# A change to a kernel

A Trainium2 kernel in raw Bass. Each change is traced through the code before it is run; then its result is given, and at the end why.

## The inputs

From the reference program:

~~~python
D_MODEL = 1024
BATCH = 1
SEQ = 256
DEPTH = 2
HEAD_DIM = 64
RET_DIM = D_MODEL // 4
RET_HEADS = RET_DIM // HEAD_DIM
RET_CHUNK = 128
SSD_DIM = D_MODEL // 2
SSD_HEADS = SSD_DIM // HEAD_DIM
SSD_GROUPS = 2
SSD_STATE = 64
SSD_CONV = 4
SSD_CHUNK = 128
SSD_CONV_DIM = SSD_DIM + 2 * SSD_GROUPS * SSD_STATE
SWA_DIM = D_MODEL // 4
SWA_HEADS = SWA_DIM // HEAD_DIM
SWA_KV_HEADS = 2
SWA_KV_DIM = SWA_KV_HEADS * HEAD_DIM
WINDOW = 128
REL_BUCKETS = 32
REL_MAX_DIST = WINDOW
MIX_DIM = RET_DIM + SSD_DIM + SWA_DIM
IN_SIZES = (RET_DIM, RET_DIM, RET_DIM, RET_DIM,
            SSD_DIM, SSD_CONV_DIM, SSD_HEADS,
            SWA_DIM, SWA_KV_DIM, SWA_KV_DIM)
IN_DIM = sum(IN_SIZES)
D_FF = 2816
N_EXPERTS = 8
TOP_K = 2
D_FF_EXPERT = 3584
N_DENSE = (DEPTH + 1) // 2
N_MOE = DEPTH // 2
DEEPNORM_ALPHA = (2 * DEPTH) ** 0.25
DEEPNORM_BETA = (8 * DEPTH) ** -0.25
LN_EPS = 1e-5
CHUNK = 64
N_MEM = 256
MLSTM_HEADS = 4
MLSTM_WIDTH = D_MODEL
QKV_BLOCK = 4
MLSTM_CONV = 4
def setup_inputs(seed=0):
    out = dict(first_inputs(seed))
    for name, value in second_inputs(seed + 1).items():
        if name != "x":
            out[name + "_2"] = value
    return out
def setup_inputs(seed=0):
    import zlib
    import numpy as np
    out = dict(_drawn_inputs(seed))
    spreads = {}
    factors = {'conv_b': 3.517,
     'ssd_norm_w': 2.783,
     'sinks': 7.304,
     'router_b': 4.965,
     'ml_conv_b_2': 3.308,
     'ml_norm_g_2': 6.043,
     'ml_skip_2': 8.0,
     'cv_ln_g_2': 4.883,
     'cv_ln_b_2': 5.718,
     'cv_b_pw_2': 3.518,
     'norm_x_2': 8.0,
     'norm_mem_2': 8.0,
     'norm_ffn_2': 2.706,
     'ffn_b_up_2': 2.691,
     'ffn_dw_b_2': 2.776,
     'final_norm_2': 2.786}
    for name, (base, spread) in spreads.items():
        noise = np.random.default_rng([zlib.crc32(name.encode()), seed]).standard_normal(out[name].shape)
        drawn = base * np.exp(spread * noise) if base else spread * noise
        out[name] = __import__('jax').numpy.asarray(drawn.astype(out[name].dtype))
    for name, factor in factors.items():
        out[name] = (out[name] * factor).astype(out[name].dtype)
    return out
~~~

## The kernel

This version passes the check below. Parts that the changes do not touch are left out, as marked.

~~~python
import math
import numpy as np
import concourse.bass as bass
from concourse import mybir
from contextlib import ExitStack
F32 = mybir.dt.float32
F32R = mybir.dt.float32r
I32 = mybir.dt.int32
ACT = mybir.ActivationFunctionType
ALU = mybir.AluOpType
AX = mybir.AxisListType.X
AP = bass.AP
# ... lines 13 to 21 left out
NRAW = 4
# ... lines 23 to 59 left out
    for nm, r, key in (("b_ada", 48, "b_ada"), ("conv_b", 6, "conv_b"), ("ssd_norm", 4, "ssd_norm_w")):
# ... lines 61 to 65 left out
    for nm, r, key in (("norm_mix", 8, "norm_mix_2"), ("b_in", 48, "b_in_2"), ("ml_conv_b", 8, "ml_conv_b_2"),
                       ("ml_norm_g", 8, "ml_norm_g_2"), ("ml_skip", 8, "ml_skip_2"), ("cv_dw_b", 8, "cv_dw_b_2"),
                       ("cv_ln_g", 8, "cv_ln_g_2"), ("cv_ln_b", 8, "cv_ln_b_2"), ("cv_b_pw", 8, "cv_b_pw_2"),
                       ("norm_x", 8, "norm_x_2"), ("norm_mem", 8, "norm_mem_2"), ("norm_ffn", 8, "norm_ffn_2"),
                       ("ffn_b_up", 44, "ffn_b_up_2"), ("ffn_dw_b", 44, "ffn_dw_b_2")):
        rows.append((two(nm), r, A[key].rearrange("l (r q) -> (l r) q", q=128)))
    for nm, r, key in (("ml_conv_w", 32, "ml_conv_w_2"), ("cv_dw_w", 248, "cv_dw_w_2"), ("ffn_dw_w", 132, "ffn_dw_w_2")):
        rows.append((two(nm), r, A[key].rearrange("l k (r q) -> (l k r) q", q=128)))
    return rows
def u_fm(w, n0, n1, key):
    return [(key, w[:, n:min(n + 256, n1)].rearrange("(c p) n -> p c n", p=128)) for n in range(n0, n1, 256)]
def u_tm(w, k0, k1, key):
    return [(key, w[128 * k:128 * (k + 2), :].rearrange("(c p) n -> p c n", p=128)) for k in range(k0, k1, 2)]
def u_blk(w, n0, n1, key, kc=4):
# ... lines 80 to 94 left out
def u_moe(wg, wu, wd):
    out = []
    for n in range(7 * NEXP + 1):
        x, b = n // 7, n % 7
        if x < NEXP:
            out += u_blk(wg[x], 512 * b, 512 * b + 512, f"moe{x}g") + u_blk(wu[x], 512 * b, 512 * b + 512, f"moe{x}u")
        if n > 0:
# ... lines 102 to 108 stand in the diff
        out += u_fm(w, 2304, 2312, f"in{l}dt") + u_fm(w, 1536, 2304, f"in{l}x") + u_fm(w, 2312, 2568, f"in{l}q")
        out += u_fm(w, 2568, 2696, f"in{l}k") + u_fm(w, 2696, 2824, f"in{l}v")
        for j in range(3):
            out += u_blk(w, 512 * j, 512 * j + 512, f"in{l}r{j}")
        out += u_tm(A["w_out"][l], 0, 8, f"out{l}")
# ... lines 114 to 136 stand in the diff
    def __init__(self, sem, unit=1):
        self.sem, self.unit, self.n, self.total, self.at = sem, unit, 0, 0, {}
    def up(self, *step):
        self.n += self.unit
        self.total = max(self.total, self.n)
        if step:
            assert self.at.setdefault(step, self.n) == self.n, step
        return self.sem, self.unit
# ... lines 145 to 148 left out
    def all(self):
        return self.sem, max(self.total, 1)
# ... lines 151 to 161 left out
def emit_program(nc, ctx, A, out):
    signals = []
    def sig(name, unit=1):
        signals.append(Signal(ctx.enter_context(nc.semaphore(name)), unit))
        return signals[-1]
# ... lines 167 to 181 left out
    PS = ctx.enter_context(nc.psum_tensor("PS", [128, 8, 512], F32))
# ... lines 183 to 188 left out
    def ar(off, *shape):
        n = int(np.prod(shape))
        assert off + n <= ARENA, (off, shape)
        a = AR[:, off:off + n]
        if len(shape) == 2:
            a = a.rearrange("p (a b) -> p a b", a=shape[0])
        if len(shape) == 3:
            a = a.rearrange("p (a b c) -> p a b c", a=shape[0], b=shape[1])
        return a
# ... lines 198 to 215 left out
    SMT = sm(256)
    HSC, HSH = sm(8), sm(8)
    FLAG = sm(1).bitcast(I32)
# ... lines 219 to 226 stand in the diff
    hi, lo, used = sig("hi"), sig("lo"), sig("used")
    pe_fm, act_fm, dve_fm, act_ev, pe_tm = sig("pe_fm"), sig("act_fm"), sig("dve_fm"), sig("act_ev"), sig("pe_tm")
    pe_front, act_front, dve_front = sig("pe_front"), sig("act_front"), sig("dve_front")
    pe_ada, dve_ada = sig("pe_ada"), sig("dve_ada")
    pe_mix, act_mix, dve_mix, pool_mix = sig("pe_mix"), sig("act_mix"), sig("dve_mix"), sig("pool_mix")
    pe_res, act_res, dve_res = sig("pe_res"), sig("act_res"), sig("dve_res")
    act_ffn, dve_ffn = sig("act_ffn"), sig("dve_ffn")
    pe_moe, act_moe, dve_moe = sig("pe_moe"), sig("act_moe"), sig("dve_moe")
    pe_two, act_two, dve_two, pool_two = sig("pe_two"), sig("act_two"), sig("dve_two"), sig("pool_two")
# ... lines 236 to 264 left out
    def pcol(name, i=0):
        o = pc_at[name] + i
        return PC[:, o:o + 1]
    def pcols(name, n, i=0):
        o = pc_at[name] + i
# ... lines 270 to 280 stand in the diff
    ring, slot_of, before, held = [0, 1], [], [], {}
    EARLY = {CH["in0dt"][0]: NRAW + 3, CH["in0x"][2]: NRAW + 4, CH["in0q"][0]: NRAW + 5}
    EARLY_AT = {NRAW + 3: 1536, NRAW + 4: 13602, NRAW + 5: 6144}
# ... lines 284 to 291 stand in the diff
            slot_of.append(EARLY[i])
        else:
            slot_of.append(ring[0])
# ... lines 295 to 301 stand in the diff
        if slot_of[i] < NRAW:
            return RAW[:, slot_of[i], 0:size(i)]
        o = EARLY_AT[slot_of[i]] if i in EARLY else 2048 * (slot_of[i] - NRAW)
        return AR[:, o:o + size(i)]
    def hi_of(i):
        return HI[:, nth[i] % NH, 0:size(i)].rearrange("p (c n) -> p c n", c=plan[i][1].shape[1])
    def lo_of(i):
        return LO[:, nth[i] % NH, 0:size(i)].rearrange("p (c n) -> p c n", c=plan[i][1].shape[1])
# ... lines 310 to 322 stand in the diff
            *raw[slot_of[i]].up(i))
    def split_hi(a):
        n = cursor["hi"]
        cursor["hi"] += 1
        if n < len(halved):
            i = halved[n]
            a.wait_ge(*raw[slot_of[i]](i))
            if n >= NH:
                a.wait_ge(*used(halved[n - NH]))
            a.activation(HI[:, n % NH, 0:size(i)], raw_at(i), ACT.Copy).then_inc(*hi.up(i))
    def split_lo(v):
        m = cursor["lo"]
        cursor["lo"] += 1
        if m < len(halved):
            i = halved[m]
            n = size(i)
            v.wait_ge(*hi(i))
            v.tensor_tensor(LO[:, m % NH, 0:n], raw_at(i), HI[:, m % NH, 0:n].bitcast(F32), ALU.subtract).then_inc(
                *lo.up(i))
# ... lines 342 to 371 left out
    def pe_gemm_fm(t, key, H, L, banks, ready):
        for j, i in enumerate(CH[key]):
            b, nbs = banks[j % len(banks)], max(1, plan[i][1].shape[2] // 128)
            t.wait_ge(*lo(i))
            if j >= len(banks):
                t.wait_ge(*act_ev(key, j - len(banks)))
# ... lines 378 to 386 left out
            z.then_inc(*used.up(i))
    def pe_gemm_tm(t, key, H, L, banks, ready, between=None):
        for j, i in enumerate(CH[key]):
            if between:
                between(j)
            t.wait_ge(*lo(i))
            t.wait_ge(*ready(j))
            mm_down(t, i, lambda c: H[:, 2 * j + c, :], lambda c: L[:, 2 * j + c, :], banks, j == 0, j == 3,
                    key).then_inc(*used.up(i))
# ... lines 396 to 411 left out
    def pe_to_fm(t, tag, src, banks, half=None, order=(0, 1, 2, 3), ready=None):
        for n, cp in enumerate(order):
            b = banks[cp % len(banks)]
            if n >= len(banks):
                t.wait_ge(*dve_fm(tag, "lo", order[n - len(banks)]))
            if half and cp % 2 == 0:
                t.wait_ge(*half(cp // 2))
            if ready:
                t.wait_ge(*ready(cp))
            turn(t, [(PS[:, b, 256 * ci + 128 * tt:256 * ci + 128 * tt + 128],
                      src[:, tt, 128 * (2 * cp + ci):128 * (2 * cp + ci) + 128])
                     for ci in range(2) for tt in range(2)]).then_inc(*pe_fm.up(tag, cp))
    def fm_bank(banks, cp, ci):
        return PS[:, banks[cp % len(banks)], 256 * ci:256 * ci + 256]
    def act_fm_scaled(a, tag, banks, H, scale, order=(0, 1, 2, 3)):
# ... lines 427 to 432 left out
    def dve_fm_scaled(v, tag, banks, H, L, scale, order=(0, 1, 2, 3)):
# ... lines 434 to 443 left out
    def act_fm_biased(a, tag, banks, func, scale, bias, cols=XF):
# ... lines 445 to 450 left out
    def dve_fm_biased(v, tag, H, L, cols=XF):
# ... lines 452 to 475 left out
        a.activation(tt, tt, ACT.Exp, scale=-1.0).then_inc(*sa.up(*step, "exp"))
# ... lines 477 to 506 left out
    ADA, ADA_OF = [], []
    for blocks, cols, slots, accs in (([(0, 0)], 2048, [ar(8192 + 2048 * i, 2048) for i in range(4)], [ar(2304, 2048)]),
                                      ([(0, 1), (0, 2)], 1024, [RAW[:, 2, 0:1024], RAW[:, 2, 1024:2048]], [RAW[:, 3, :]]),
                                      ([(1, 0), (1, 1), (1, 2)], 2048, [ar(8192, 2048), ar(10240, 2048)],
                                       [ar(12288, 2048), ar(14336, 2048)])):
# ... lines 512 to 521 left out
    def ada_load(s, m):
        l, b, k, c0, cols, sl, slot, acc, prev, _ = ADA[m]
# ... lines 524 to 529 left out
    def ada_step(v, m):
        l, b, k, c0, cols, sl, slot, acc, _, acc_user = ADA[m]
# ... lines 532 to 641 left out
        a.activation(COS, ang, ACT.Sin, scale=0.5).then_inc(*act_front.up("cos"))
# ... lines 643 to 748 left out
        for nb in range(2):
# ... lines 750 to 772 left out
    XD = ar(14626, 2, 512)
# ... lines 774 to 783 left out
    mx, ng, den, ek = [SMT[:, 128 + 8 * i:136 + 8 * i] for i in range(4)]
    def halves(a):
        return a.rearrange("p (t h) -> p t h", t=2)
    def pe_mixer1(t, l):
# ... lines 788 to 923 left out
        for k in range(2):
            for h in range(8):
                xv = lambda j: XD[:, j, 64 * h:64 * h + 64]
# ... lines 927 to 952 left out
    def act_mixer1(a, l):
# ... lines 954 to 1053 left out
        for k in range(2):
            a.wait_ge(*dve_mix("gated", l, k))
            for g in range(2):
                z = a.activation(SQR[:, k, 256 * g:256 * g + 256], XS[:, k, 256 * g:256 * g + 256], ACT.Square,
                                 scale=1.0 / 16, accum_out=m4[:, 2 * k + g:2 * k + g + 1])
# ... lines 1059 to 1071 left out
    def dve_mixer1(v, l):
# ... lines 1073 to 1250 left out
        for k in range(2):
            v.wait_ge(*pe_mix("y", l, k))
            v.tensor_tensor(XS[:, k, :], PS[:, 4 + k, :], XS[:, k, :], ALU.add).then_inc(*dve_mix.up())
            v.wait_ge(*act_ev(f"in{l}r2", k))
# ... lines 1255 to 1269 left out
        if l == 1:
            v.wait_ge(*pe_res("rows", "scale", 1))
# ... lines 1272 to 1289 left out
    def pe_ffn(t, key, tag, free_g, free_u, done, before_end):
        n = 0
        for p in range(N_PAIRS + 1):
            if p < N_PAIRS:
                for half, nm in ((0, "g"), (1, "u")):
                    i, b = CH[key + nm][p], (p % 2) * 2 + half
                    t.wait_ge(*lo(i))
                    if p > 1:
                        t.wait_ge(*(free_u(p - 2) if half else free_g(p - 2)))
                    if p + half == 0:
                        for q in range(4):
                            t.wait_ge(*dve_fm(tag, "lo", q))
# ... lines 1302 to 1304 left out
                    mm_fm(t, i, b, X1H, X1L, 1, range(8)).then_inc(*used.up(i))
                    done(n, p)
                    n += 1
            for q in downs(p):
                i = CH[key + "d"][q]
                t.wait_ge(*lo(i))
                t.wait_ge(*dve_ffn(key, "lo", q))
                if q == N_PAIRS - 1:
                    before_end()
                mm_down(t, i, lambda c: RH3[:, q % 3, c, :], lambda c: RL3[:, q % 3, c, :], [4, 5, 6, 7], q == 0,
                        q == N_PAIRS - 1, key + "d").then_inc(*used.up(i))
                done(n, p)
                n += 1
    def act_hidden(a, key, p, src):
        a.wait_ge(*dve_ffn(key, "hid", p))
        if p > 2:
            a.wait_ge(*used(CH[key + "d"][p - 3]))
        a.activation(RH3[:, p % 3].rearrange("p c n -> p (c n)"), src, ACT.Copy).then_inc(*act_ffn.up(key, "hi", p))
    def dve_hidden(v, key, p, src):
        v.wait_ge(*act_ffn(key, "hi", p))
        v.tensor_tensor(RL3[:, p % 3].rearrange("p c n -> p (c n)"), src,
                        RH3[:, p % 3].rearrange("p c n -> p (c n)").bitcast(F32), ALU.subtract).then_inc(
            *dve_ffn.up(key, "lo", p))
    def ada_of(n):
# ... lines 1329 to 1335 stand in the diff
            s.dma_start(MEM[:, k, :], A["mem_2"][0, 128 * k:128 * k + 128, :]).then_inc(*mem_in.up(k))
    def act_memory_squares(a):
        act_squares(a, MEM, lambda k, ns: MSQ[:, k, ns], lambda q: mem_in(1), "mem")
    def dve_memory(v):
        v.wait_ge(*pool_rs("rms", "mem"))
        dve_scale(v, MEM, MEM, RSM, "mem")
    def pe_memory(t):
        t.wait_ge(*dve_two("normed", 1, "mem"))
        t.wait_ge(*act_res("rows", (0, 1), 1))
        for cp in range(4):
            if cp > 1:
                t.wait_ge(*act_front("late", (1, 2)[cp - 2]))
            turn(t, [(PS[:, MEM_BANKS[cp], 256 * ci + 128 * tt:256 * ci + 128 * tt + 128],
                      MEM[:, tt, 128 * (2 * cp + ci):128 * (2 * cp + ci) + 128])
                     for ci in range(2) for tt in range(2)]).then_inc(*pe_fm.up("mem", cp))
    def act_memory(a):
        for cp in range(4):
            a.wait_ge(*pe_fm("mem", cp))
            a.activation(MT[:, 2 * cp:2 * cp + 2, :], PS[:, MEM_BANKS[cp], :].rearrange("p (c n) -> p c n", c=2),
# ... lines 1355 to 1369 stand in the diff
                t.wait_ge(*dve_ffn("ffn", "hid", p - 1))
# ... lines 1371 to 1376 left out
        pe_to_fm(t, ("f", 0), X, [2, 3], lambda nb: dve_res("z", 0, 0, nb))
        pe_ffn(t, "ffn", ("f", 0), lambda p: act_ffn("ffn", "silu", p) if p not in (2, 5) else dve_ada("mod", 3 + p // 3),
               lambda p: dve_ffn("ffn", "hid", p), done, before_end)
    def act_ffn1(a):
# ... lines 1381 to 1383 left out
        for p in range(N_PAIRS):
            split_hi(a)
            split_hi(a)
            a.wait_ge(*used(CH["ffng"][p]))
# ... lines 1388 to 1401 left out
    def dve_ffn1(v):
# ... lines 1403 to 1408 left out
        def hidden(p):
            v.wait_ge(*act_ffn("ffn", "silu", p))
            v.wait_ge(*used(CH["ffnu"][p]))
# ... lines 1412 to 1447 left out
    GL = X1L[:, :, :].rearrange("p a b -> p (a b)").rearrange("p (s c n) -> p s c n", s=2, c=8)
# ... lines 1449 to 1455 stand in the diff
            turn(t, [(PS[:, cp, 256 * ci + 128 * tt:256 * ci + 128 * tt + 128],
# ... lines 1457 to 1459 left out
        t.wait_ge(*misc.all())
# ... lines 1461 to 1471 left out
    def act_router(a):
        a.wait_ge(*dve_res("combined", 1, 0))
        for cp in range(4):
            a.wait_ge(*pe_moe("xf", cp))
            for ci in range(2):
                c = 2 * cp + ci
                z = a.activation(XF[:, c, :], PS[:, cp, 256 * ci:256 * ci + 256], ACT.Identity, bias=HSH[:, c:c + 1],
                                 scale=HSC[:, c:c + 1])
# ... lines 1480 to 1482 left out
    def dve_router(v):
# ... lines 1484 to 1499 left out
        mine, other = view(LGT, [8, 2], [1, 8], [0, 8]), view(LGT, [8, 2], [0, 8], [1, 8])
        low = view(CST[:, C_LOW:C_LOW + 64], [0, 2], [8, 8], [1, 8])
        v.tensor_tensor(CMP, other, mine, ALU.is_gt)
        v.tensor_tensor(CM2, other, mine, ALU.is_equal).then_inc(*dve_moe.up())
# ... lines 1504 to 1613 left out
    def pe_moe_program(t):
# ... lines 1615 to 1618 left out
        for n in range(7 * NEXP + 1):
            x, b = n // 7, n % 7
            for q, nm in ((0, "g"), (1, "u")) if x < NEXP else ():
                bk = 2 * q + n % 2
                for k in range(2):
                    i = CH[f"moe{x}{nm}"][2 * b + k]
                    t.wait_ge(*lo(i))
# ... lines 1626 to 1633 left out
                    z.then_inc(*used.up(i))
# ... lines 1635 to 1641 left out
    def pe_down(t, n):
        x, b = n // 7, n % 7
        for half in range(2):
            i = CH[f"moe{x}d"][2 * b + half]
            t.wait_ge(*lo(i))
# ... lines 1647 to 1656 left out
            z.then_inc(*used.up(i))
# ... lines 1658 to 1663 left out
    def act_hidden_moe(a, n):
        a.wait_ge(*pe_moe("hid", n))
        if n > 2:
            a.wait_ge(*used(CH[f"moe{(n - 3) // 7}d"][2 * ((n - 3) % 7) + 1]))
        a.activation(RHm[:, n % 3], PS[:, 4, :].rearrange("p (c n) -> p c n", c=4), ACT.Copy).then_inc(
            *act_moe.up("hid", n))
    def dve_hidden_moe(v, n):
        v.wait_ge(*act_moe("hid", n))
# ... lines 1672 to 1678 stand in the diff
        act_turn(a, 0)
        for n in range(7 * NEXP + 1):
# ... lines 1681 to 1685 left out
            if x < NEXP:
                split_hi(a)
                a.wait_ge(*used(CH[f"moe{x}g"][2 * b + 1]))
# ... lines 1689 to 1693 left out
                split_hi(a)
# ... lines 1695 to 1701 stand in the diff
        for k in range(2):
# ... lines 1703 to 1707 left out
        for n in range(7 * NEXP + 1):
# ... lines 1709 to 1713 left out
            if x < NEXP:
# ... lines 1715 to 1719 left out
                v.wait_ge(*used(CH[f"moe{x}u"][2 * b + 1]))
# ... lines 1721 to 1730 left out
    def dve_y(v, x):
        if x > 1:
            v.wait_ge(*pe_moe("scatter", x - 2, 3))
        for nb in range(2):
            ns = slice(512 * nb, 512 * nb + 512)
            v.wait_ge(*(pe_moe("lastdown") if (x, nb) == (7, 0) else used(CH[f"moe{x}d"][13])))
            z = v.tensor_tensor(YE[:, x % 2, ns], PS[:, 5 + nb, :], GB2[:, ns], ALU.mult)
        z.then_inc(*dve_moe.up("y", x))
# ... lines 1739 to 1744 stand in the diff
                dve_scatter(v, 7, 2 * k + nb)
                v.wait_ge(*dve_moe("scatter", 7, 2 * k + nb))
# ... lines 1747 to 1751 left out
            v.wait_ge(*gains(1, 1, 1))
# ... lines 1753 to 1772 left out
    def sp_rest(s):
# ... lines 1774 to 1787 left out
        s.wait_ge(*dve_rest("scatter", 7, 3))
# ... lines 1789 to 1854 left out
    def dve_rest_body(v):
        for x in range(NEXP):
# ... lines 1857 to 1865 left out
            for q in range(4):
                k, ns = q // 2, slice(512 * (q % 2), 512 * (q % 2) + 512)
                v.wait_ge(*pe_rest("scatter", x, q))
                v.tensor_tensor(X[:, k, ns], X[:, k, ns], PS[:, 7, :], ALU.add).then_inc(
                    *dve_rest.up("scatter", x, q))
        v.wait_ge(*dve_rest("scatter", 7, 3))
# ... lines 1872 to 1892 left out
    MF = ar(12552, 8, 256)
    KT, VM = ar(4336, 8, 256), ar(6408, 2, 1024)
    YM, GT = SZ2, ar(8456, 8, 256)
    UT = ar(14600, 2, 1024)
# ... lines 1897 to 1903 left out
    def act_small(a):
        for l in range(2):
            a.dma_start(WG[:, l], A["ml_w_gate_2"][l].rearrange("(c p) n -> p c n", p=128)).then_inc(*small_in.up())
            for j, nm in enumerate(("ml_wq_2", "ml_wk_2", "ml_wv_2")):
                a.dma_start(WB[:, 3 * l + j, :].rearrange("p (c d) -> p c d", d=4),
                            A[nm][l].rearrange("(c n) k d -> (n k) c d", n=32)).then_inc(*small_in.up())
# ... lines 1910 to 1921 left out
        for nb in range(2):
# ... lines 1923 to 1929 left out
    def fm_places(l):
        order = [(f"in2{l}m", j) for j in range(4)]
# ... lines 1932 to 1939 stand in the diff
        ready = lambda tag: lambda q: dve_fm((tag, l), "lo", q)
        places = fm_places(l)
        def chunk(key, j, H, L, first=None, middle=None):
            i, (b, prev) = CH[key][j], places[key, j]
            t.wait_ge(*lo(i))
            if prev:
                t.wait_ge(*act_ev(*prev))
# ... lines 1947 to 1954 left out
            mm_fm(t, i, b, H, L, 1, range(8)).then_inc(*used.up(i))
        def values_rows(q):
            k, hf = q // 2, q % 2
            if q == 0:
                t.wait_ge(*dve_two("bd", 2, l))
                t.wait_ge(*act_ev(f"in2{l}m", 3))
# ... lines 1961 to 1965 left out
            z.then_inc(*pe_two.up("vt", q, l))
        def product(j, cp, src, off, earlier):
# ... lines 1968 to 1973 left out
            z.then_inc(*pe_two.up("qkv", j, cp, l))
        def gates(j, part, first, last):
            for k in range(2):
                for n, c in enumerate(part):
                    src = (QF, KF, VF)[j]
# ... lines 1979 to 1984 stand in the diff
        chunk(f"in2{l}a", 0, X1H, X1L)
# ... lines 1986 to 2017 left out
        for h in range(4):
# ... lines 2019 to 2025 left out
            z.then_inc(*pe_two.up("scores", h, l))
# ... lines 2027 to 2030 left out
        t.matmul(PS[:, 2, 8:16], tri, SPF[:, 8:16], start=False, stop=True).then_inc(*pe_two.up("cumsum", l))
# ... lines 2032 to 2035 left out
        def highest(hs):
            for h in hs:
                if h == 2:
                    t.wait_ge(*dve_two("norm", l))
                t.matmul(PS[:, 3 - h // 2, 256 * (h % 2):256 * (h % 2) + 256], view(ident[0:4, h:h + 1], [0, 128]), MR,
                         start=True, stop=True).then_inc(*pe_two.up("maxall", h, l))
# ... lines 2042 to 2047 left out
        def values():
# ... lines 2049 to 2053 left out
            z.then_inc(*pe_two.up("den", l))
            for h in range(4):
# ... lines 2056 to 2058 left out
                t.matmul(PS[:, SB[h], 256:512], EE[:, h, 256:384], val(1), start=False, stop=True).then_inc(
                    *pe_two.up("values", h, l))
        chunk(f"in2{l}z", 3, X1H, X1L, middle=values)
# ... lines 2062 to 2064 left out
        t.wait_ge(*act_two("den", l))
        t.wait_ge(*dve_two("heads", l))
# ... lines 2067 to 2081 stand in the diff
            w = raw_at(i).rearrange("p (c n) -> p c n", c=8)
            for k in range(2):
                for c in range(8):
                    z = t.matmul(PS[:, b, 256 * k:256 * k + 256], MF[:, c, 128 * k:128 * k + 128], w[:, c, :],
                                 start=(c == 0), stop=(c == 7))
            z.then_inc(*used.up(i))
        t.wait_ge(*act_two("memory", l))
        keys(0)
# ... lines 2090 to 2096 stand in the diff
            t.wait_ge(*dve_two("tap", 2 * cp, 30, l))
            t.wait_ge(*dve_two("tap", 2 * cp + 1, 30, l))
# ... lines 2099 to 2111 stand in the diff
        pe_gemm_tm(t, f"out2{l}", X1H, X1L, [4, 5, 6, 7], lambda j: dve_two("mergedlo", j, l))
        rows_of_values(2, 2)
        pe_to_fm(t, ("nx", l), XN, [4, 5, 6, 7], lambda nb: dve_two("normed", nb, "x", l))
# ... lines 2115 to 2120 stand in the diff
                    z = t.matmul(PS[:, 4 + h, 256 * k:256 * k + 256], QTx[:, c, 128 * k:128 * k + 128], KT[:, c, :],
                                 start=(c == 2 * h), stop=(c == 2 * h + 1))
            z.then_inc(*pe_two.up("xs", h, l))
        rows_of_values(3, 0)
        for h in range(4):
# ... lines 2126 to 2129 left out
            turn(t, [(PS[:, b, 256 * n_ + 128 * k:256 * n_ + 128 * k + 128],
                      P4[:, h, 256 * k + 128 * n_:256 * k + 128 * n_ + 128])
                     for n_ in range(2) for k in range(2)]).then_inc(*pe_two.up("xpt", h, l))
        for h in range(4):
            t.wait_ge(*act_two("xpt", h, l))
            t.wait_ge(*act_ev(f"xv{l}", h))
# ... lines 2136 to 2138 left out
                                 VM[:, n_, 256 * h + 128 * dc:256 * h + 128 * dc + 128], PTx[:, h, 256 * n_:256 * n_ + 256],
                                 start=(n_ == 0), stop=(n_ == 1))
# ... lines 2141 to 2146 stand in the diff
               lambda n, p: None, lambda: None)
    def xn(k, ns):
        return XN[:, k, ns]
    def act_layer2(a, l):
        places = fm_places(l)
        def ev_bias(key, j, dst, func, name, off, pad=0):
            a.wait_ge(*used(CH[key][j]))
# ... lines 2154 to 2157 left out
            z.then_inc(*act_ev.up(key, j))
        def ev_copy(key, j, dst, bank):
            a.wait_ge(*used(CH[key][j]))
            a.activation(dst[:, 2 * j:2 * j + 2, :], PS[:, bank, :].rearrange("p (c n) -> p c n", c=2),
                         ACT.Copy).then_inc(*act_ev.up(key, j))
        def ev_vt(q):
            a.wait_ge(*pe_two("vt", q, l))
            a.activation(VT[:, q // 2, 512 * (q % 2):512 * (q % 2) + 512], PS[:, 4 + q % 2, :], ACT.Copy).then_inc(
                *act_two.up("vt", q, l))
        def ev_qkv(j, cp, dst):
            a.wait_ge(*pe_two("qkv", j, cp, l))
# ... lines 2169 to 2178 left out
        def first_taps(j):
            a.wait_ge(*dve_two("glu", j, l))
            for c in (2 * j, 2 * j + 1):
# ... lines 2182 to 2191 stand in the diff
            a.wait_ge(*act_ev(f"in2{l}m", j))
            for c in (2 * j, 2 * j + 1):
                z = a.activation(XC[:, c, :], XM[:, c, 0:256], ACT.Identity, bias=pcol(f"ml_conv_b{l}", c),
                                 scale=pcol(f"ml_conv_w{l}", c))
# ... lines 2196 to 2199 left out
        ev_vt(0)
        ev_vt(1)
        first_taps(0)
        ev_a(1)
        ev_qkv(2, 0, VF[:, 0:2, :])
        ev_qkv(2, 1, VF[:, 2:4, :])
        ev_g(1)
        ev_vt(2)
# ... lines 2208 to 2212 left out
        a.wait_ge(*pe_two("gates", 2, 3, l))
# ... lines 2214 to 2223 left out
        for cp in range(4):
# ... lines 2225 to 2230 stand in the diff
        a.wait_ge(*dve_two("norm", l))
# ... lines 2232 to 2237 left out
        a.wait_ge(*pe_two("den", l))
# ... lines 2239 to 2241 left out
        for c in range(8):
            z = a.activation(XC[:, c, :], XC[:, c, :], ACT.Copy, scale=pcol(f"ml_skip{l}", c))
        z.then_inc(*act_two.up("skip", l))
        def ev_values(j, bank):
            a.wait_ge(*used(CH[f"xv{l}"][j]))
            a.activation(VM[:, :, 256 * j:256 * j + 256], PS[:, bank, :].rearrange("p (k n) -> p k n", k=2),
                         ACT.Copy).then_inc(*act_ev.up(f"xv{l}", j))
# ... lines 2249 to 2255 stand in the diff
        ev_bias(f"in2{l}s", 3, GS, ACT.Sigmoid, f"b_in{l}", 32)
        split_hi(a)
        ev_copy(f"xk{l}", 0, KT, places[f"xk{l}", 0][0])
# ... lines 2259 to 2268 stand in the diff
            a.activation(UT[:, :, 256 * cp:256 * cp + 256], PS[:, FOUR[cp], :].rearrange("p (t n) -> p t n", t=2),
                         ACT.Copy).then_inc(*act_two.up("ut", cp, l))
# ... lines 2271 to 2284 stand in the diff
            a.activation(X1H[:, 2 * j:2 * j + 2, :], YM[:, 2 * j:2 * j + 2, :], ACT.Copy).then_inc(
# ... lines 2286 to 2290 left out
        act_fm_scaled(a, ("nx", l), [4, 5, 6, 7], X1H, lambda c: pcol(f"norm_x{l}", c))
        ev_values(2, 2)
# ... lines 2293 to 2303 left out
        ev_values(3, 0)
        for h in range(4):
            a.wait_ge(*pe_two("xpt", h, l))
            a.activation(PTx[:, h, :], PS[:, 2 + h % 2, :], ACT.Copy).then_inc(*act_two.up("xpt", h, l))
        for h in range(4):
            a.wait_ge(*pe_two("xo", h, l))
            a.activation(X2H[:, 2 * h:2 * h + 2, :], PS[:, 4 + h, :].rearrange("p (c n) -> p c n", c=2),
# ... lines 2311 to 2317 stand in the diff
        a.wait_ge(*pool_two("ffnpad", l))
        for p in range(N_PAIRS):
            for q, nm in ((0, "g"), (1, "u")):
                a.wait_ge(*used(CH[key + nm][p]))
# ... lines 2322 to 2337 left out
    def dve_layer2(v, l):
# ... lines 2339 to 2359 left out
        def glu(j):
            v.wait_ge(*act_ev(f"in2{l}g", j))
# ... lines 2362 to 2366 left out
        v.wait_ge(*small_in.all())
# ... lines 2368 to 2426 left out
        for h in range(4):
            v.wait_ge(*pe_two("scores", h, l))
# ... lines 2429 to 2440 left out
        for h in range(4):
            v.wait_ge(*pe_two("values", h, l))
# ... lines 2443 to 2466 left out
        v.wait_ge(*act_ev(f"in2{l}z", 3))
# ... lines 2468 to 2484 left out
        def gate_ym(j):
            v.wait_ge(*act_ev(f"mld{l}", j))
# ... lines 2487 to 2498 left out
        gate_ym(3)
# ... lines 2500 to 2505 stand in the diff
                z = v.bn_stats(STT[:, k, 6 * i:6 * i + 6], UT[:, k, 512 * i:512 * i + 512])
# ... lines 2507 to 2513 left out
        v.wait_ge(*pool_rs("ut", l))
# ... lines 2515 to 2522 stand in the diff
            o, ym = YC[:, 2 * j:2 * j + 2, :], YM[:, 2 * j:2 * j + 2, :]
            v.wait_ge(*act_ev(f"in2{l}t", 3))
            v.wait_ge(*act_ev(f"cvp{l}", j))
# ... lines 2526 to 2545 left out
        def highest(h):
            v.wait_ge(*pe_two("xs", h, l))
# ... lines 2548 to 2578 left out
        key = f"ff2{l}"
# ... lines 2580 to 2666 left out
    def gpsimd_program(g):
# ... lines 2668 to 2670 left out
        for l in range(2):
            g.wait_ge(*dve_fm(("h", l), "lo", 3))
# ... lines 2673 to 2681 left out
    def gpsimd_program2(g):
        pool_last_norm(g)
        for l in range(2):
            pool_rms(g, "mix", l)
            g.wait_ge(*dve_fm(("n1", l), "lo", 3))
# ... lines 2687 to 2691 left out
            pool_rsqrt(g, RS, MV[:, :, 1], LN_EPS, "ut", l)
            pool_rms(g, "x", l)
            pool_rms(g, "ffn", l)
            g.wait_ge(*dve_fm(("nf", l), "lo", 3))
# ... lines 2696 to 2698 left out
                  14: (11, 12), 15: (13, 14), 16: (15,)}
# ... lines 2700 to 2710 stand in the diff
                ada_load(s, ADA1 + 1)
# ... lines 2712 to 2731 left out
    def sync_program2(s):
        sp_stream(s, moe_last + 6, len(plan))
        s.wait_ge(*dve_two("attx", 3, 1))
        s.dma_start(FN, AP(A["final_norm_2"].tensor, A["final_norm_2"].offset, [[0, 128], [1, D]])).then_inc(*fin_in.up())
        for k in range(2):
            s.wait_ge(*dve_two("done", k, 1))
            s.dma_start(out[0, 128 * k:128 * k + 128, :], XN[:, k, :]).then_inc(*stored.up())
        s.wait_ge(*stored.all())
# ... lines 2740 to 2792 left out
    arrays, A = {}, {}
# ... lines 2794 to 2796 left out
        A[name] = nc.dram_tensor(f"in_{name}_dram", a.shape, mybir.dt.from_np(a.dtype), kind="ExternalInput").ap()
# ... lines 2798 to 2804 left out
~~~

## The check

Each version is built for the chip and then run in the instruction-level simulator with its race detector on. The run must end, and the outputs must be finite and agree with the reference within bounds. A version can fail by a data race, a semaphore race, a deadlock, NaN or inf, wrong values, a read of memory that it has not written, or a refusal by the build. The simulator fills memory that was never written with NaN and refuses most reads of bytes that still belong to an earlier tile.

## Change 1, to the kernel above

~~~diff
--- before.py
+++ after.py
@@ -102,7 +102,11 @@
             x, b = (n - 1) // 7, (n - 1) % 7
             out += u_tm(wd[x], 4 * b, 4 * b + 4, f"moe{x}d")
     return out
-def stream_plan(A):
+EARLY_KEYS = ((0, 1), (0, 2), (0, 3), (1, 2), (1, 3))
+def stream_plan(A, mem):
+    def early(n):
+        l, j = EARLY_KEYS[n]
+        return u_fm(A["xa_wk_2"][l], 256 * j, 256 * j + 256, "ek")
     out = []
     for l in range(2):
         w = A["w_in"][l]
@@ -114,23 +118,30 @@
         if l == 0:
             out += u_ffn(A["ffn_w_gate"][0], A["ffn_w_up"][0], A["ffn_w_down"][0], 0, "ffn")
         else:
+            out += [("mf", mem)] + early(0)
             out += u_moe(A["expert_w_gate"][0], A["expert_w_up"][0], A["expert_w_down"][0])
     for l in range(2):
         w = A["w_in_2"][l]
-        out += u_fm(w, 0, 1024, f"in2{l}m")
+        if l == 0:
+            out += u_fm(w, 0, 256, "in20m") + [("mf", mem)] + early(1) + early(2) + u_fm(w, 256, 1024, "in20m")
+        else:
+            out += early(4) + u_fm(w, 0, 1024, "in21m")
         for n in range(0, 1024, 256):
             out += u_fm(w, 2048 + n, 2304 + n, f"in2{l}a") + u_fm(w, 3072 + n, 3328 + n, f"in2{l}g")
         out += u_fm(w, 1024, 2048, f"in2{l}z") + u_fm(w, 4096, 5120, f"in2{l}s")
         wk, wv = A["xa_wk_2"][l], A["xa_wv_2"][l]
         out += u_fm(wk, 0, 256, f"xk{l}") + u_fm(A["ml_w_down_2"][l], 0, 1024, f"mld{l}")
-        out += u_fm(wk, 256, 512, f"xk{l}") + u_fm(w, 5120, 6144, f"in2{l}t")
-        out += u_fm(wk, 512, 1024, f"xk{l}") + u_fm(wv, 0, 512, f"xv{l}")
+        if l == 1:
+            out += u_fm(wk, 256, 512, "xk1")
+        out += u_fm(w, 5120, 6144, f"in2{l}t") + u_fm(wv, 0, 512, f"xv{l}")
         out += u_fm(A["cv_w_pw_2"][l], 0, 1024, f"cvp{l}")
         out += u_tm(A["w_out_2"][l], 0, 8, f"out2{l}")
         out += u_fm(wv, 512, 768, f"xv{l}")
         out += u_fm(A["xa_wq_2"][l], 0, 1024, f"xq{l}")
         out += u_fm(wv, 768, 1024, f"xv{l}")
         out += u_tm(A["xa_wo_2"][l], 0, 8, f"xo{l}")
+        if l == 0:
+            out += early(3)
         out += u_ffn(A["ffn_w_up_2"][l], A["ffn_w_up_2"][l], A["ffn_w_down_2"][l], D_FF, f"ff2{l}")
     return out
 class Signal:
@@ -219,8 +230,8 @@
     cst0, cst, hot, xin, small = sig("cst0", 16), sig("cst", 16), sig("hot", 16), sig("xin", 16), sig("small", 16)
     par0, par, par_late = sig("par0", 16), sig("par", 16), sig("par_late", 16)
     misc, bias_out, bias_in = sig("misc", 16), sig("bias_out", 16), sig("bias_in", 16)
-    gains, mem_in, mem_out, mf_in, small_in, fin_in, stored = (
-        sig("gains", 16), sig("mem_in", 16), sig("mem_out", 16), sig("mf_in", 16), sig("small_in", 16), sig("fin_in", 16),
+    gains, mem_in, mem_out, mf_in, keys_out, keys_in, small_in, fin_in, stored = (
+        sig("gains", 16), sig("mem_in", 16), sig("mem_out", 16), sig("mf_in", 16), sig("keys_out", 16), sig("keys_in", 16), sig("small_in", 16), sig("fin_in", 16),
         sig("stored", 16))
     raw = [sig(f"raw{i}", 16) for i in range(NRAW + 6)]
     ada_in = [sig(f"ada{i}", 16) for i in range(6)]
@@ -270,11 +281,13 @@
         return PC[:, o:o + n]
     def modc(l, part, c):
         return MOD[:, l, 8 * part + c:8 * part + c + 1]
-    plan = stream_plan(A)
+    mem_cols, early_cols = nc.dram_tensor("scr_mem", [128, 2048], F32), nc.dram_tensor("scr_keys", [5, 128, 512], F32)
+    plan = stream_plan(A, mem_cols[:].rearrange("p (c n) -> p c n", c=8))
     CH = {}
     for i, u in enumerate(plan):
         CH.setdefault(u[0], []).append(i)
-    whole = {i for l in range(2) for key in (f"xk{l}", f"xv{l}") for i in CH[key]}
+    whole = {i for key in ("xk0", "xv0", "xk1", "xv1", "ek", "mf") for i in CH[key]}
+    last_use = {CH["mf"][0]: CH["ek"][0], CH["mf"][1]: CH["ek"][2]}
     halved = [i for i in range(len(plan)) if i not in whole]
     nth = {i: n for n, i in enumerate(halved)}
     moe_first, moe_last = CH["moe0g"][0], CH["moe7d"][-1]
@@ -284,8 +297,8 @@
     for i in range(len(plan)):
         if i == CH["ffng"][0]:
             ring += [2, 3]
-        if i == moe_first:
-            ring += [NRAW, NRAW + 1, NRAW + 2]
+        if i == moe_first + 4:
+            ring = [NRAW, NRAW + 1, NRAW + 2] + ring
         if i == moe_last + 1:
             ring = [r for r in ring if r < NRAW]
         if i in EARLY:
@@ -295,7 +308,6 @@
             ring.append(ring.pop(0))
         before.append(held.get(slot_of[i]))
         held[slot_of[i]] = i
-    extra_first = min(i for i in range(len(plan)) if slot_of[i] >= NRAW and i not in EARLY)
     def size(i):
         return plan[i][1].shape[1] * plan[i][1].shape[2]
     def raw_at(i):
@@ -310,13 +322,15 @@
     cursor = {"hi": 0, "lo": 0}
     def load(s, i):
         if before[i] is not None:
-            s.wait_ge(*(used if before[i] in whole else lo)(before[i]))
+            s.wait_ge(*(used if before[i] in whole else lo)(last_use.get(before[i], before[i])))
         elif slot_of[i] in (2, 3):
             s.wait_ge(*dve_ada("step", ADA1 - 1))
             s.wait_ge(*pe_ada("sum", 2))
         elif slot_of[i] == NRAW + 4:
             s.wait_ge(*dve_ada("step", 7))
-        elif slot_of[i] == NRAW:
+        if i == CH["mf"][0]:
+            s.wait_ge(*mem_out.all())
+        if slot_of[i] == NRAW and before[i] is None:
             s.wait_ge(*dve_moe("selected"))
             s.wait_ge(*pe_moe("ranked"))
         s.dma_start(raw_at(i).rearrange("p (c n) -> p c n", c=plan[i][1].shape[1]), plan[i][1]).then_inc(
@@ -1329,7 +1343,6 @@
         return ADA1 + n - (n > 8) - (n > 17) - (n > 26)
     MEM, MSQ, MT = ar(8192, 2, 1024), ar(10240, 2, 1024), ar(13602, 8, 256)
     MEM_BANKS = (0, 1, 3, 2)
-    mem_cols = nc.dram_tensor("scr_mem", [128, 2048], F32)
     def sp_memory(s):
         s.wait_ge(*dve_ada("step", len(ADA) - 1))
         for k in range(2):
@@ -1355,15 +1368,42 @@
                          ACT.Copy).then_inc(*act_fm.up("mem", cp))
         a.wait_ge(*act_fm("mem", 3))
         a.dma_start(mem_cols[:], MT.rearrange("p c n -> p (c n)")).then_inc(*mem_out.up())
-    def sp_memory_cols(s, l):
-        s.wait_ge(*mem_out.all())
-        s.wait_ge(*pe_two("scores", 3, l))
-        s.dma_start(MF.rearrange("p c n -> p (c n)"), mem_cols[:]).then_inc(*mf_in.up(l))
-    def act_memory_cols(a, l):
-        a.wait_ge(*mf_in(l))
+    def sp_memory_cols(s, tag, free):
+        s.wait_ge(*free)
+        s.dma_start(MF.rearrange("p c n -> p (c n)"), mem_cols[:]).then_inc(*mf_in.up(tag))
+    def act_memory_cols(a, tag, l, arrived, cols):
+        a.wait_ge(*arrived)
         for c in range(8):
-            z = a.activation(MF[:, c, :], MF[:, c, :], ACT.Copy, scale=pcol(f"norm_mem{l}", c))
-        z.then_inc(*act_two.up("memory", l))
+            z = a.activation(cols[:, c, :], cols[:, c, :], ACT.Copy, scale=pcol(f"norm_mem{l}", c))
+        z.then_inc(*act_two.up("memory", tag))
+    def raw_cols(i):
+        return raw_at(i).rearrange("p (c n) -> p c n", c=8)
+    def pe_keys(t, i, cols, bank):
+        t.wait_ge(*raw[slot_of[i]](i))
+        w = raw_cols(i)
+        for nb in range(2):
+            for c in range(8):
+                z = t.matmul(PS[:, bank, 256 * nb:256 * nb + 256], w[:, c, 128 * nb:128 * nb + 128], cols[:, c, :],
+                             start=(c == 0), stop=(c == 7))
+        z.then_inc(*used.up(i))
+    EARLY_ROOM = [ar(o, 512) for o in (16128, 11528, 12040, 11528, 12040)]
+    def act_early(a, n, bank):
+        a.wait_ge(*used(CH["ek"][n]))
+        if n == 3:
+            a.wait_ge(*keys_out(2))
+        a.activation(EARLY_ROOM[n], PS[:, bank, :], ACT.Copy).then_inc(*act_ev.up("ek", n))
+    def act_early_out(a, n):
+        a.wait_ge(*act_ev("ek", n))
+        if n:
+            a.wait_ge(*keys_out(n - 1))
+        a.dma_start(early_cols[n], EARLY_ROOM[n]).then_inc(*keys_out.up(n))
+    def sp_early_keys(s, l):
+        mine = [n for n in range(5) if EARLY_KEYS[n][0] == l]
+        s.wait_ge(*pe_two("values", 3, l))
+        s.wait_ge(*keys_out(mine[-1]))
+        for n in mine:
+            j = EARLY_KEYS[n][1]
+            s.dma_start(KT[:, 2 * j:2 * j + 2, :].rearrange("p c n -> p (c n)"), early_cols[n]).then_inc(*keys_in.up(n))
     def pe_ffn1(t):
         def done(n, p):
             if n in (9, 18, 28):
@@ -1449,7 +1489,10 @@
     RHm = X2H[:, :, :].rearrange("p a b -> p (a b)").rearrange("p (s c n) -> p s c n", s=4, c=4)
     RLm = X2L[:, :, :].rearrange("p a b -> p (a b)").rearrange("p (s c n) -> p s c n", s=4, c=4)
     def pe_router(t):
+        t.wait_ge(*act_two("memory", "router"))
+        pe_keys(t, CH["ek"][0], raw_cols(CH["mf"][0]), 3)
         t.wait_ge(*act_res("rows", "gate", 1))
+        t.wait_ge(*act_ev("ek", 0))
         for cp in range(4):
             if cp % 2 == 0:
                 t.wait_ge(*dve_res("z", 1, 0, cp // 2))
@@ -1672,7 +1715,10 @@
         v.tensor_tensor(RLm[:, n % 3], PS[:, 4, :].rearrange("p (c n) -> p c n", c=4), RHm[:, n % 3].bitcast(F32),
                         ALU.subtract).then_inc(*dve_moe.up("hidlo", n))
     def act_moe_program(a):
+        act_memory_cols(a, "router", 0, raw[slot_of[CH["mf"][0]]](CH["mf"][0]), raw_cols(CH["mf"][0]))
+        act_early(a, 0, 3)
         act_router(a)
+        act_early_out(a, 0)
         split_hi(a)
         act_gather(a, 0, 0)
         act_gather(a, 0, 1)
@@ -1695,7 +1741,9 @@
                 act_between(a, x, b, "u")
             if n > 0:
                 split_hi(a)
+            if 0 < n < 56:
                 split_hi(a)
+        act_memory_cols(a, "experts", 0, raw[slot_of[CH["mf"][1]]](CH["mf"][1]), raw_cols(CH["mf"][1]))
     def dve_moe_program(v):
         dve_router(v)
         dve_select(v, 0)
@@ -1739,6 +1787,10 @@
     def pe_last_scatter(t):
         for q in range(4):
             pe_scatter(t, 7, q)
+        t.wait_ge(*act_two("memory", "experts"))
+        pe_keys(t, CH["ek"][1], raw_cols(CH["mf"][1]), 4)
+        t.wait_ge(*dve_moe("scatter", 7, 2))
+        pe_keys(t, CH["ek"][2], raw_cols(CH["mf"][1]), 2)
     def dve_last_norm(v):
         for k in range(2):
             for nb in range(2):
@@ -1932,8 +1984,8 @@
         order += [(f"in2{l}{nm}", j) for j in range(4) for nm in "ag"]
         order += [(f"in2{l}z", j) for j in range(4)] + [(f"in2{l}s", j) for j in range(4)]
         order += [(f"xk{l}", 0)] + [(f"mld{l}", j) for j in range(4)]
-        order += [(f"xk{l}", 1)] + [(f"in2{l}t", j) for j in range(4)]
-        order += [(f"xk{l}", 2), (f"xk{l}", 3), (f"xv{l}", 0), (f"xv{l}", 1)] + [(f"cvp{l}", j) for j in range(4)]
+        order += ([(f"xk{l}", 1)] if l else []) + [(f"in2{l}t", j) for j in range(4)]
+        order += [(f"xv{l}", 0), (f"xv{l}", 1)] + [(f"cvp{l}", j) for j in range(4)]
         return {at: (n % 2, order[n - 2] if n > 1 else None) for n, at in enumerate(order)}
     FOUR = [2, 3, 4, 5]
     def pe_layer2(t, l):
@@ -1979,6 +2031,10 @@
                     z = t.matmul(PS[:, 6 + k, 0:8], src[:, c % 4 if j == 2 else c, 128 * k:128 * k + 128],
                                  WG[:, l, 8 * j + c, :], start=first and n == 0, stop=last and n == len(part) - 1)
             z.then_inc(*pe_two.up("gates", j, part[-1], l))
+        if l == 0:
+            t.wait_ge(*act_ev("ek", 1))
+        else:
+            pe_keys(t, CH["ek"][4], MF, 2)
         pe_to_fm(t, ("n1", l), XN, [4, 5, 6, 7], lambda nb: dve_two("normed", nb, "mix", l))
         for j in range(4):
             chunk(f"in2{l}m", j, X1H, X1L, first=ready("n1") if j == 0 else None)
@@ -2067,15 +2123,9 @@
         pe_to_fm(t, ("ht", l), HT, FOUR)
         chunk(f"in2{l}s", 3, X1H, X1L)
         def keys(j):
-            i, (b, prev) = CH[f"xk{l}"][j], places[f"xk{l}", j]
-            t.wait_ge(*raw[slot_of[i]](i))
+            b, prev = places[f"xk{l}", j]
             t.wait_ge(*act_ev(*prev))
-            w = raw_at(i).rearrange("p (c n) -> p c n", c=8)
-            for nb in range(2):
-                for c in range(8):
-                    z = t.matmul(PS[:, b, 256 * nb:256 * nb + 256], w[:, c, 128 * nb:128 * nb + 128], MF[:, c, :],
-                                 start=(c == 0), stop=(c == 7))
-            z.then_inc(*used.up(i))
+            pe_keys(t, CH[f"xk{l}"][j], MF, b)
         def rows_of_values(j, b):
             i = CH[f"xv{l}"][j]
             t.wait_ge(*raw[slot_of[i]](i))
@@ -2090,7 +2140,8 @@
         chunk(f"mld{l}", 0, X2H, X2L, first=ready("ht"))
         for j in range(1, 4):
             chunk(f"mld{l}", j, X2H, X2L)
-        keys(1)
+        if l == 1:
+            keys(1)
         for j in range(4):
             chunk(f"in2{l}t", j, X1H, X1L)
         for cp in range(4):
@@ -2099,13 +2150,12 @@
             turn(t, [(PS[:, FOUR[cp], 256 * tt + 128 * ci:256 * tt + 128 * ci + 128],
                       UC[:, 2 * cp + ci, 128 * tt:128 * tt + 128]) for ci in range(2) for tt in range(2)]).then_inc(
                 *pe_two.up("ut", cp, l))
-        keys(2)
-        keys(3)
-        t.wait_ge(*dve_two("utn", l))
-        pe_to_fm(t, ("ut", l), UT, FOUR)
         for j in range(2):
             t.wait_ge(*act_ev(*places[f"xv{l}", j][1]))
             rows_of_values(j, places[f"xv{l}", j][0])
+            if j == 0:
+                t.wait_ge(*dve_two("utn", l))
+                pe_to_fm(t, ("ut", l), UT, FOUR)
         chunk(f"cvp{l}", 0, X2H, X2L, first=ready("ut"))
         for j in range(1, 4):
             chunk(f"cvp{l}", j, X2H, X2L)
@@ -2115,6 +2165,7 @@
         t.wait_ge(*act_ev(f"cvp{l}", 3))
         pe_gemm_fm(t, f"xq{l}", X1H, X1L, [0, 1], ready("nx"))
         t.wait_ge(*act_ev(f"xq{l}", 3))
+        t.wait_ge(*keys_in(4 if l else 2))
         for h in range(4):
             for k in range(2):
                 for c in (2 * h, 2 * h + 1):
@@ -2141,6 +2192,9 @@
             z.then_inc(*pe_two.up("xo", h, l))
         t.wait_ge(*dve_two("xolo", 3, l))
         pe_gemm_tm(t, f"xo{l}", X2H, X2L, [4, 5, 6, 7], lambda j: dve_two("xolo", j, l))
+        if l == 0:
+            t.wait_ge(*act_two("memory", "next"))
+            pe_keys(t, CH["ek"][3], MF, 2)
         pe_to_fm(t, ("nf", l), XN, [4, 5, 6, 7], lambda nb: dve_two("normed", nb, "ffn", l))
         key = f"ff2{l}"
         pe_ffn(t, key, ("nf", l), lambda p: act_ffn(key, "pad", p, 0), lambda p: act_ffn(key, "pad", p, 1),
@@ -2182,10 +2236,15 @@
                 z = a.activation(UC[:, c, :], UP[:, c, 0:256], ACT.Identity, bias=pcol(f"cv_dw_b{l}", c),
                                  scale=pcol(f"cv_dw_w{l}", c))
             z.then_inc(*act_two.up("tap", j, l))
+        if l == 0:
+            act_early(a, 1, 4)
+            act_early_out(a, 1)
         act_squares(a, X, xn, lambda q: dve_two("ffnx", q, 0) if l else dve_res("x", 1, 1, q), "mix", l)
+        n = 4 if l else 2
+        act_early(a, n, 2)
+        act_early_out(a, n)
         act_fm_scaled(a, ("n1", l), [4, 5, 6, 7], X1H, lambda c: pcol(f"norm_mix{l}", c))
-        if l == 1:
-            split_hi(a)
+        split_hi(a)
         a.wait_ge(*pool_two("xmpad", l))
         for j in range(4):
             ev_bias(f"in2{l}m", j, XM, ACT.Identity, f"b_in{l}", 0, 3)
@@ -2225,6 +2284,7 @@
             ev_qkv(1, cp, KF[:, 2 * cp:2 * cp + 2, :])
         first_taps(3)
         act_softplus(a, act_two, dve_two, soft, "soft", l)
+        a.wait_ge(*keys_out(4 if l else 2))
         for j in range(2):
             ev_bias(f"in2{l}z", j, SZ2, ACT.Silu, f"b_in{l}", 8)
             split_hi(a)
@@ -2249,7 +2309,7 @@
         for j in range(2):
             ev_bias(f"in2{l}s", j, GS, ACT.Sigmoid, f"b_in{l}", 32)
             split_hi(a)
-        act_memory_cols(a, l)
+        act_memory_cols(a, l, l, mf_in(l), MF)
         ev_bias(f"in2{l}s", 2, GS, ACT.Sigmoid, f"b_in{l}", 32)
         split_hi(a)
         act_to_fm(a, ("ht", l), X2H, XC)
@@ -2259,10 +2319,11 @@
         for j in range(4):
             ev_copy(f"mld{l}", j, YM, places[f"mld{l}", j][0])
             split_hi(a)
-        ev_copy(f"xk{l}", 1, KT, places[f"xk{l}", 1][0])
+        if l == 1:
+            ev_copy("xk1", 1, KT, places["xk1", 1][0])
         for j in range(4):
             ev_bias(f"in2{l}t", j, GT, ACT.Sigmoid, f"b_in{l}", 40)
-            if j == 0:
+            if j < 3:
                 split_hi(a)
         def ev_ut(cp):
             a.wait_ge(*pe_two("ut", cp, l))
@@ -2271,14 +2332,10 @@
         a.wait_ge(*dve_two("ymgate", 3, l))
         for cp in range(4):
             ev_ut(cp)
-        for j in (2, 3):
-            ev_copy(f"xk{l}", j, KT, places[f"xk{l}", j][0])
-            split_hi(a)
+        ev_values(0, places[f"xv{l}", 0][0])
+        split_hi(a)
         act_fm_biased(a, ("ut", l), FOUR, ACT.Silu, lambda c: pcol(f"cv_ln_g{l}", c), lambda c: pcol(f"cv_ln_b{l}", c), UC)
-        for j in range(2):
-            ev_values(j, places[f"xv{l}", j][0])
-            if j == 0:
-                split_hi(a)
+        ev_values(1, places[f"xv{l}", 1][0])
         for j in range(4):
             ev_bias(f"cvp{l}", j, YC, ACT.Identity, f"cv_b_pw{l}", 0)
             a.wait_ge(*dve_two("merged", j, l))
@@ -2311,7 +2368,12 @@
                          ACT.Copy).then_inc(*act_two.up("xo", h, l))
         for _ in range(3):
             split_hi(a)
+        if l == 0:
+            act_memory_cols(a, "next", 1, mf_in("next"), MF)
         act_squares(a, X, xn, lambda q: dve_two("attx", q, l), "ffn", l)
+        if l == 0:
+            act_early(a, 3, 2)
+            act_early_out(a, 3)
         act_fm_scaled(a, ("nf", l), [4, 5, 6, 7], X1H, lambda c: pcol(f"norm_ffn{l}", c))
         split_hi(a)
         key = f"ff2{l}"
@@ -2500,6 +2562,8 @@
         conv_taps(12)
         split_lo(v)
         conv_taps(240)
+        split_lo(v)
+        split_lo(v)
         def ut_stats(i):
             v.wait_ge(*act_two("ut", 2 * i + 1, l))
             for k in range(2):
@@ -2515,8 +2579,6 @@
         for k in range(2):
             z = v.tensor_scalar(UT[:, k, :], UT[:, k, :], MV[:, k, 0:1], RS[:, k:k + 1], ALU.subtract, ALU.mult)
         z.then_inc(*dve_two.up("utn", l))
-        split_lo(v)
-        split_lo(v)
         dve_fm_biased(v, ("ut", l), X2H, X2L, UC)
         split_lo(v)
         for j in range(4):
@@ -2700,11 +2762,15 @@
     def sp_stream(s, first, last):
         for i in range(first, last):
             for l in range(2):
-                if i == (extra_first if l else CH["out0"][3] + 1):
+                if i == (moe_first if l else CH["out0"][3] + 1):
                     s.wait_ge(*dve_fm(("mix", l), "lo", 3))
                     sp_gains(s, l, 0)
                 if i == CH[f"in2{l}s"][1]:
-                    sp_memory_cols(s, l)
+                    sp_memory_cols(s, l, pe_two("scores", 3, l))
+                if i == CH[f"mld{l}"][2]:
+                    sp_early_keys(s, l)
+            if i == CH["ek"][3]:
+                sp_memory_cols(s, "next", used(CH["xv0"][3]))
             n = i - CH["ffng"][0] - 8
             if n == -1:
                 ada_load(s, ADA1)
~~~

### Trace

**Step 1. The hunks in order.**
- `EARLY_KEYS`, `stream_plan`: five key units "ek" and two "mf" units (memory columns) join the stream; `xk0` keeps block 0 and `xk1` blocks 0 and 1.
- Signals `keys_out`, `keys_in`; DRAM `scr_mem` moved up, `scr_keys` [5,128,512] new.
- `whole`, `last_use`; the ring gains slots 4 to 6 at `moe_first + 4`, at its front.
- `load`: new `mem_out` wait, and the slot `NRAW` wait restated.
- Helpers: `act_memory_cols` with tags, `pe_keys`, `act_early`, `act_early_out`, `sp_early_keys`, `EARLY_ROOM`.
- Router: ek0 in bank 3. Last scatter: ek1 in bank 4, ek2 in bank 2.
- Layer 2: ek4 (layer 1 head) and ek3 (layer 0 tail) in bank 2; `places` shortened; `xv` and `ut` reordered; `split_hi`/`split_lo` calls moved.
- `sp_stream`: gains at `moe_first`, early keys at `mld[2]`, and MF "next" at ek3.

**Step 2. Do the key blocks cover KT once?** Layer 0 has j=0 from `ev_copy(f"xk{l}", 0...)` and j=1,2,3 from ek0 to ek2. Layer 1 has j=0,1 from `xk1` and j=2,3 from ek3, ek4. Scaling uses `norm_mem0` for "router" and "experts", `norm_mem1` for "next". Each KT pair holds 2×256 = 512 columns, the shape of `early_cols[n]`. Covered.

**Step 3. Slots around the router.** Let mf0 take A and ek0 B; then moe0 g0 takes C, g1 D, u0 A, u1 B. u0 waits `used(last_use.get(...))` = used(ek0), and so does u1. Unit `moe_first + 4` gets slot 4 with `before[i] is None`, so "selected" and "ranked" are awaited; 5 and 6 follow on the same queue. Overwriting mf0 while ek0 reads it is closed by `last_use`.

**Step 4. Could ACT split u0 before the router?** That would hang: u0 needs ek0, which needs `act_two("memory", "router")`, later on ACT. The earlier split counts are left out. A clue: the old loop's two calls under `n > 0`, plus one before it, suggest the lead grows by one over the MoE; the new `if 0 < n < 56` drops that one. A lead of two gives g0, g1 before the router, and in20m0, in20m1 after the experts. This is consistent but not proven.

**Step 5. After the experts.** The four RAW slots hold in20m0, mf1, ek1, ek2. in20m1 waits lo(in20m0); in20m2 waits used(ek2) through `last_use`; in20m3 waits used(ek1). PE runs ek1 and ek2 in `pe_last_scatter`, without in20m2. ACT's restored `split_hi(a)` for layer 0 comes after `act_early(a, n, 2)`, when ek2 is used. If DVE's MoE program reached lo(in20m2), it would hang before scatter 7; its lines are left out.

**Step 6. Split totals.** ACT: −1 at n=56, +1 at the head of layer 0; +2 in the `t` loop, −2 with the removed `xk` loop; −1 and +1 at `ev_values`. DVE only moves two calls earlier. All `xk` units were already whole, so `halved` keeps its length. Totals agree.

**Step 7. The moved splits near `cvp`.** Take layer 0: t0..t3 in A..D, xv0 A, xv1 B, cvp0 C, cvp1 D, cvp2 A, cvp3 B. If the split at t2 is cvp2, it needs used(xv0). PE reaches `rows_of_values(0)` after the ut turns, which need DVE taps 30; `conv_taps(240)` precedes the two moved `split_lo`. The previous occupant of xv0's bank is t2, whose `act_ev` precedes that split. So ACT stalls but PE moves on. For cvp3, xv1 needs act_ev t3 and "utn"; the two moved `split_lo` need only cvp0 and cvp1, and "utn" follows them. No cycle through these raw slots. Layer 1 adds xk1[1], rotating the slots by one with the same dependencies.

**Step 8. PSUM.** Bank 3 for ek0: the earlier memory turn there was drained by ACT before "router" (`a.wait_ge(*act_fm("mem", 3))`). PE then waits `act_ev("ek", 0)` before reusing banks 0 to 3. A DVE reader of bank 3 from the "rows" work of layer 1 would no longer be covered by the later "z" wait; its bank is left out. Bank 4 for ek1 is followed by `t.wait_ge(*act_ev("ek", 1))` before turn banks 4 to 7. Bank 2 for ek2 waits scatter (7, 2); that scatter's bank is hidden. For ek3, bank 2 held xpt h=2, awaited by PE; FFN pair 1 reuses bank 2 after `dve_fm(tag, "lo", q)`, itself behind ACT's early copy. For ek4, the last downs waited on the hidden values of pairs 9 and 10, so pair 9's bank is drained. The Trainium skill's PSUM page calls unsynchronised same-bank, same-quadrant access an error; no printed pair lacks a wait.

**Step 9. Rooms.** Rooms 1 to 4 are columns 11528..12552. The wait `keys_out(4 if l else 2)` stands before the Silu writes to `SZ2`. Room 3 reuses room 1 after `keys_out(2)`; room 4 reuses room 2, with that same wait earlier on ACT. Room 0 ends at 16640, under UT's 16648, so it fits the arena. What the feed-forward pads occupy while room 3's DMA drains, and while MF waits for ek4, is left out.

**Step 10. DMA ordering.** The DMA page says completion is not FIFO, so counts on a shared semaphore matter. Each `act_early_out(n)` waits `keys_out(n - 1)`, so values 16..80 are unambiguous. `keys_in(2)` = 48 and `keys_in(4)` = 80 are full totals of what has been issued. `sp_early_keys` waits `keys_out(mine[-1])`, covering the DRAM read after write. `mf_in` goes 16, 32, 48 for 0, "next", 1, each consumed before the next.

**Step 11. MF lifetime and parameters.** "next" waits used(xv0[3]), MF's last layer-0 read. ek3 and ek4 both precede layer 1's `n1` turn on PE, and layer 1's reload waits scores 3. `norm_mem0` is read as early as the router; the late parameter evacuations, apparently `act_front("late", ...)`, precede the memory turns that ACT awaited. `mem_out` is awaited before mf0, and SP's later reads follow it.

**Step 12. KT writes by DMA.** They wait `pe_two("values", 3, l)`, earlier than the former copies; the region's previous tenants are hidden. At `mld[2]` SP stalls only on z3-era work, whose units are already loaded.

**Step 13. Weighing.** No printed line yields a failure. A deadlock from hidden split leads ranks first among the risks, then a race on hidden arena or PSUM tenants. The riskiest new access is loading over mf1's slot, closed by `last_use.get(before[i], before[i])`. The forecast is a pass.

Verdict before the run: it passes the check (chance of passing: 69 in 100).

### Result

The version passed the check. It also gave the right result on a Trainium2 chip.

## Why change 1 passed

A near version failed with a semaphore race:

~~~text
SemaphoreRace: Activation (I-17042) waits for semaphore $115 keys_out >= 16, which can be met by Activation (I-1654) (incremented it to 16) and also by Activation (I-16963) (incremented it to 48): on hardware the wait may pass after either.
~~~

From that version to this one:

~~~diff
--- before.py
+++ after.py
@@ -1390,9 +1390,11 @@
     def act_early(a, n, bank):
         a.wait_ge(*used(CH["ek"][n]))
-        if n > 2:
-            a.wait_ge(*keys_out(n - 1))
+        if n == 3:
+            a.wait_ge(*keys_out(2))
         a.activation(EARLY_ROOM[n], PS[:, bank, :], ACT.Copy).then_inc(*act_ev.up("ek", n))
     def act_early_out(a, n):
         a.wait_ge(*act_ev("ek", n))
+        if n:
+            a.wait_ge(*keys_out(n - 1))
         a.dma_start(early_cols[n], EARLY_ROOM[n]).then_inc(*keys_out.up(n))
     def sp_early_keys(s, l):
@@ -2259,6 +2261,4 @@
         first_taps(0)
         ev_a(1)
-        if l == 0:
-            a.wait_ge(*keys_out(0))
         ev_qkv(2, 0, VF[:, 0:2, :])
         ev_qkv(2, 1, VF[:, 2:4, :])
~~~

Five stores of key blocks share one semaphore: `a.dma_start(early_cols[n], EARLY_ROOM[n]).then_inc(*keys_out.up(n))`, at totals 16, 32, 48, 64 and 80. That sharing is the weak place. The protecting line is `a.wait_ge(*keys_out(n - 1))` under `if n:` in `act_early_out`, so each store is issued only after the previous one has landed.

The near version lacked it. Its `if n > 2:` wait left stores 0, 1 and 2 unordered, and layer 0 later waited `keys_out(0)`, which is 16, before `ev_qkv(2, 0, VF[:, 0:2, :])`. The message names that wait, met by I-1654 (to 16) and by I-16963 (to 48). I-16963 is likely the store of block 2.

The DMA page gives the reason: completion is not first-in first-out per issuing engine, and two DMAs in flight on one semaphore can fill an earlier count. This version drops the late wait. The chained wait before store 1 already proves on ACT that store 0 has left its room, `ar(16128, 512)`, before `VF` is written. The removed wait's place suggests `VF` shares those bytes; its address is not printed.

The trace in hindsight. Step 10 decided it: it quotes the chained wait and recounts the totals 16..80, 48 for `keys_in(2)` and 80 for `keys_in(4)`, all of which hold. Step 9 checks only that room 0 fits; what frees it is the same chained wait, run by `act_early_out(a, 1)` before the later ACT writes. Steps 4, 5 and 7 rest on a guessed split lead, and steps 8, 9 and 12 partly on left-out banks and tenants. The passing run settles those doubts for the simulator: no deadlock from the split leads, no refused overlap in the arena or PSUM. The chip run gave the right result too.

To carry over. When several DMAs in a change share one semaphore and a wait names an intermediate total, check that each DMA the wait does not count is ordered after that wait or after the increments it counts, and that a wait which covers a DMA also precedes any reuse of its source buffer.
